# Transformer layer with recurrent time mixing, spatial gating and routed experts

A Trainium2 kernel in raw Bass, and a series of changes to it. Each change is traced through the code, then its result is given.

The kernel runs 512 tokens of width 1024 through a first half (normalisation, a spatial gating branch, a chunked recurrence over four chunks of 128 tokens with eight heads, an output projection and a router) and then through an expert stage that streams expert weights block by block. In the first half each engine has its own instruction stream: the sync queue loads tiles and weights, the tensor engine fills PSUM banks, the scalar and vector engines empty them, and GpSimd handles powers, slices and the head norm. The calls between `products(0)` and the last `outputs` run in hardware loops named `Fori`, and that last `outputs` is written out together with the output projection, the second norm and the router. SBUF buffers and PSUM banks are reused many times under different views, and inside a half the engines are ordered by named semaphores, most of them raised on completion and many awaited at counts computed from the chunk, head or tile index.

## The inputs

The reference program's inputs, by name, type and shape:

~~~text
x: float32 [1, 512, 1024]
norm1_g: float32 [1, 1024]
w_in: float32 [1, 1024, 2560]
sgu_ln_g: float32 [1, 512]
sgu_ln_b: float32 [1, 512]
sgu_w: float32 [1, 8, 128, 128]
sgu_b: float32 [1, 8, 128]
mu_rkv: float32 [1, 3, 512]
mu_wag: float32 [1, 3, 1024]
decay_w0: float32 [1, 512]
decay_w1: float32 [1, 1024, 64]
decay_w2: float32 [1, 64, 512]
iclr_a0: float32 [1, 512]
iclr_a1: float32 [1, 1024, 64]
iclr_a2: float32 [1, 64, 512]
gate_g1: float32 [1, 1024, 128]
gate_g2: float32 [1, 128, 512]
k_k: float32 [1, 512]
k_a: float32 [1, 512]
r_k: float32 [1, 8, 64]
lnx_g: float32 [1, 512]
lnx_b: float32 [1, 512]
w_out: float32 [1, 1024, 1024]
norm2_g: float32 [1, 1024]
router_w: float32 [1, 1024, 32]
router_b: float32 [1, 32]
moe_w1: float32 [1, 32, 1024, 2048]
moe_b1: float32 [1, 32, 2048]
moe_w2: float32 [1, 32, 1024, 1024]
moe_b2: float32 [1, 32, 1024]
final_g: float32 [1024]
~~~

## The kernel

This version passes the check below. Parts that the changes do not touch are left out, as marked.

~~~python
from contextlib import ExitStack
import numpy as np
import concourse.bass as bass
from concourse import mybir
ACT = mybir.ActivationFunctionType
ALU = mybir.AluOpType
AX_X = mybir.AxisListType.X
F32 = mybir.dt.float32
F32R = mybir.dt.float32r
I32 = mybir.dt.int32
U32 = mybir.dt.uint32
P = 128
D = 1024
T = 512
NT = T // P
KD = D // P
SG = 512
NF = SG // P
H = 8
HD = 64
C = P
LEVELS = 6
E = 32
TOPK = 4
NOVF = (T * TOPK) // (P + 1)
NB = E + NOVF
NT1 = NB + 1
FE = 2 * D
LIMIT = 7.0
ALPHA = 1.702
DECAY = float(np.exp(-0.5))
RMS_EPS = 1e-5
LN_EPS = 1e-5
LNX_EPS = 64e-5
# ... lines 35 to 40 left out
CST, NCST = columns(("ident", P), ("tri", 2 * C), ("mask", 4 * C), ("below", P), ("lev1", P),
                    ("ones", P), ("ident64", HD), ("head", NF * H), ("iota_e", E), ("iota_b", NT1),
                    ("iota_r", P), ("tok", NT), ("half", H * NT), ("over", E + 1), ("part", 1))
VEC, NVEC = columns(("norm1", KD), ("mu_rkv", 3 * NF), ("mu_wag", 3 * KD), ("a0", NF),
# ... lines 45 to 75 left out
    def __init__(self, eng, sem, base=0):
        self.eng, self.sem, self.base, self.n = eng, sem, base, 0
# ... lines 78 to 81 left out
def program(nc, a):
    with ExitStack() as whole:
        sems = {}
        def sem(name):
            if name not in sems:
                sems[name] = whole.enter_context(nc.semaphore(name))
            return sems[name]
        def sb(stack, name, shape, dt=F32):
            return stack.enter_context(nc.sbuf_tensor(name, shape, dt))
        PS = whole.enter_context(nc.psum_tensor("PS", [P, 8, 512], F32))
# ... lines 92 to 102 left out
        xn_dram = nc.dram_tensor("xn_rows", [T, D], F32, kind="Internal").ap()
        h_dram = nc.dram_tensor("h_rows", [T, D], F32, kind="Internal").ap()
        y_dram = nc.dram_tensor("y_rows", [NB * P, D], F32, kind="Internal").ap()
# ... lines 106 to 113 left out
def first_half(nc, st, a, sem, sb, PS, ring, cst, tok_of_row, slot_of, gate_of,
# ... lines 115 to 200 left out
    N_ACT_USES = 30
    def hN(j):
        return kkT[:, :, :].rearrange("p a b -> p (a b)")[:, (j % 2) * D:(j % 2 + 1) * D] if j < 2 else \
            icT[:, :, :].rearrange("p a b -> p (a b)")[:, (j % 2) * D:(j % 2 + 1) * D]
    def xN(j):
        return sgN[:, :, :].rearrange("p a b -> p (a b)")[:, (j % 2) * D:(j % 2 + 1) * D] if j < 2 else \
            rT[:, :, :].rearrange("p a b -> p (a b)")[:, (j % 2) * D:(j % 2 + 1) * D]
# ... lines 208 to 220 left out
        r_at[name] = route[:, at:at + n]
        at += n
    assert at <= KD * (T + 1)
    idxu = gateT[:, 0:NT * 8].bitcast(U32)
    def y_half(q):
        return PS[:, 5, 0:NF * HD] if q == 0 else PS[:, 6, 0:NF * HD]
    AB_BANKS = (3, 7, 6, 5)
    def at(j, first=0):
        return bass.ds(j * C + first, C)
    def xs_view(j):
        return kkT[:, :, :].rearrange("p a b -> p (a b)")[:, (j % 2) * D:(j % 2 + 1) * D]
    def sq_view(n):
        return x_t[:, :, :].rearrange("p a b -> p (a b)")[:, n * SG:(n + 1) * SG]
    kkr_wide = sq_view
    r_at["begun"] = kT[:, :, :].rearrange("p a b -> p (a b)")[:, 0:NT1 * E]
    def xsq():
        return sgN[:, 0:2, :].rearrange("p a b -> p (a b)")
    block = st.enter_context(nc.Block())
    def f(n):
        return n.rearrange("p (f c) -> p f c", f=NF)
    @block.sync
    def _(sp):
        sp.dma_start(vec[:, :], a["vec"]).then_inc(sem("vec_in"), 16)
        for j in range(2):
            sp.dma_start(x_t[:, j, :], x_rows[j]).then_inc(sem(f"x_in{j}"), 16)
        sp.dma_start(cst[:, :], a["cst"]).then_inc(sem("cst_in"), 16)
        sp.dma_start(lora_w, a["lora_1"].rearrange("(k p) n -> p k n", p=P)).then_inc(sem("lora_in"), 16)
        sp.dma_start(lora_w2[:, :], a["lora_w2"]).then_inc(sem("lora2_in"), 16)
        sp.dma_start(lora_a2[HD:P, :], a["iclr_a2"][0]).then_inc(sem("lora2_in"), 16)
        sp.dma_start(lora_g2[:, :], a["gate_g2"][0]).then_inc(sem("lora2_in"), 16)
        for j in range(2, NT):
            sp.wait_ge(sem("xs_done"), j - 1)
            sp.dma_start(x_t[:, j % 2, :], x_rows[j]).then_inc(sem(f"x_in{j % 2}"), 16)
        for k in range(KD):
            sp.dma_start(w_uv[:, k, :], w_in[:, k, 0:2 * SG]).then_inc(sem("w_uv_in"), 16)
        for k in range(KD):
            sp.dma_start(w_rkv[:, k, :], w_in[:, k, 2 * SG:5 * SG]).then_inc(sem("w_rkv_in"), 16)
        sp.dma_start(lev[:, :], a["lev"]).then_inc(sem("lev_in"), 16)
        sp.wait_ge(sem("filled"), 10 + 2 * NF)
        sp.dma_start(wsT, a["sgu_wT"]).then_inc(sem("ws_in"), 16)
        for i, name in enumerate(("sgu_ln_g", "sgu_ln_b")):
            sp.dma_start(ln_rows[:, i, :], a[name].broadcast_to([P, SG])).then_inc(sem("rows_in"), 16)
        for q in range(2):
            src = a["sgu_b"][0].rearrange("(f q) i -> q f i", q=2)[q].rearrange("(o f) i -> o f i", o=1)
            sp.dma_start(f(bs)[HD * q:HD * q + HD], src.broadcast_to([HD, NF, C])).then_inc(sem("bs_in"), 16)
        sp.wait_ge(sem("sgu_out"), NF)
        sp.dma_start(w_out, w_out_d).then_inc(sem("w_out_in"), 16)
        sp.wait_ge(sem("zeros"), 7)
        for b in range(E, NB):
            sp.dma_start(y_dram[b * P:(b + 1) * P, :].rearrange("p (a c) -> p a c", c=P),
                         blank[:, :].rearrange("p (o c) -> p o c", o=1).broadcast_to([P, D // P, P])).then_inc(sem("rows_out"), 16)
        sp.wait_ge(sem("kk_turned"), NF)
        for i, name in enumerate(("lnx_g", "lnx_b")):
            sp.dma_start(rows[:, i, :], a[name].broadcast_to([P, SG])).then_inc(sem("lnx_in"), 16)
        sp.dma_start(x_t[:, 0, :], x_rows[0]).then_inc(sem("x_in0"), 16)
        sp.wait_ge(sem("y"), NT)
        for q in range(2):
            sp.dma_start(bias_raw[q * E:(q + 1) * E, 0:FE], a["moe_b1"][0]).then_inc(sem("bias_in"), 16)
            sp.dma_start(bias_raw[q * E:(q + 1) * E, FE:FE + D], a["moe_b2"][0]).then_inc(sem("bias_in"), 16)
        sp.wait_ge(sem("y_gated"), NT)
        sp.dma_start(x_t[:, 1, :], x_rows[1]).then_inc(sem("x_in1"), 16)
        sp.wait_ge(sem("y_out"), NT)
        for k in range(6):
            sp.dma_start(ring[:, k, :], w1_rows[0, 0, k]).then_inc(sem(f"w_in{k}"), 16)
        for j in range(2, NT):
            sp.wait_ge(sem("h_done"), j - 1)
            sp.dma_start(x_t[:, j % 2, :], x_rows[j]).then_inc(sem(f"x_in{j % 2}"), 16)
        sp.wait_ge(sem("out_proj"), NT)
        for k in range(6, KD):
            sp.dma_start(ring[:, k, :], w1_rows[0, 0, k]).then_inc(sem(f"w_in{k}"), 16)
        for c in range(KD, 12):
            if c == 10:
                sp.wait_ge(sem("bias_lo"), 1)
            k = 2 * (c - KD)
            sp.dma_start(ring[:, c, :].rearrange("p (k f) -> p k f", k=2), w2_rows[0, 0, :, k:k + 2, :]).then_inc(sem("w2_first"), 16)
        for j in range(NT):
            sp.wait_ge(sem("xn_done"), j + 1)
            sp.dma_start(h_dram[j * P:(j + 1) * P, :], hN(j)).then_inc(sem("rows_out"), 16)
            sp.dma_start(xn_dram[j * P:(j + 1) * P, :], xN(j)).then_inc(sem("rows_out"), 16)
        sp.wait_ge(sem("rows_out"), 16 * (2 * NT + NOVF))
    @block.gpsimd
    def _(pool):
# ... lines 303 to 308 left out
        zeros(nc.gpsimd.memset(blank[:, :], 0.0))
        pool.wait_ge(sem("cst_in"), 16)
        half = cst[:, CST["half"]]
        for j in range(NT):
            pool.wait_ge(sem("ms"), j + 1)
            nc.gpsimd.tensor_tensor(rstd[:, j:j + 1], ss[:, j:j + 1], half[:, 0:1], ALU.pow).then_inc(sem("rstd"), 1)
            pool.wait_ge(sem("rstd"), j + 1)
        pool.wait_ge(sem("ws_in"), 16)
# ... lines 317 to 325 left out
        pool.wait_ge(sem("sgu_out"), NF)
        nc.gpsimd.tensor_copy(yT[:, 0:NF, :], uT).then_inc(sem("sgu_moved"), 1)
        pool.wait_ge(sem("sgu_moved"), 1)
        def slices(before):
            j = before + 1
            pool.wait_ge(sem("cw"), j)
            pool.sem_inc(sem("wait_only_pool"), 1)
            nc.gpsimd.tensor_copy(sgt, sgN[:, bass.ds(j, 1), :].rearrange("p a b -> p (a b)")).then_inc(sem("sliced"), 1)
            pool.wait_ge(sem("sliced"), before * 3 + 1)
            pool.wait_ge(sem("v_turned"), j)
            pool.sem_inc(sem("wait_only_pool"), 1)
            nc.gpsimd.tensor_copy(f(v_sl[:, :]), vT[:, :, at(j, 1)]).then_inc(sem("sliced"), 1)
            pool.wait_ge(sem("sliced"), before * 3 + 2)
            pool.wait_ge(sem("gate"), j)
            pool.sem_inc(sem("wait_only_pool"), 1)
            nc.gpsimd.tensor_copy(gsl[:, :], gateT[:, at(j)]).then_inc(sem("sliced"), 1)
            pool.wait_ge(sem("sliced"), before * 3 + 3)
        def norm(j):
            hd = lambda t: t.rearrange("p (h d) -> p h d", h=H)
# ... lines 345 to 352 left out
            step(nc.gpsimd.tensor_tensor(y_b, y_b, y3, ALU.add))
            pool.wait_ge(sem("gate_out"), j + 1)
            nc.gpsimd.tensor_tensor(y_b, y_b, g_sb[:, :], ALU.mult).then_inc(sem("y_gated"), 1)
            pool.wait_ge(sem("y_gated"), j + 1)
# ... lines 357 to 361 left out
        for j in range(NT):
            pool.wait_ge(sem("ms"), NT + j + 1)
            nc.gpsimd.tensor_tensor(rstd[:, j:j + 1], ss[:, j:j + 1], half[:, 0:1], ALU.pow).then_inc(sem("rstd"), 1)
            pool.wait_ge(sem("rstd"), NT + j + 1)
    @block.tensor
    def _(pe):
        pe.wait_ge(sem("cst_in"), 16)
        for j in range(NT):
            pe.wait_ge(sem("xs_done"), j + 1)
# ... lines 371 to 375 left out
        use = [0]
        def bank():
            u = use[0]
            use[0] += 1
            if u >= 6:
                pe.wait_ge(sem("emptied"), u - 5)
            return PS[:, u % 6, :]
        now, before = slice(1, T + 1), slice(0, T)
        pe.wait_ge(sem("lora_mixed"), 2)
        for m_ in range(2):
            out = bank()
            for k in range(KD):
                pe.matmul(out, lora_w[:, k, m_ * P:(m_ + 1) * P], hnT[:, k, now], start=(k == 0), stop=False)
                m = pe.matmul(out, lora_s[:, k, m_ * P:(m_ + 1) * P], hnT[:, k, before], start=False, stop=(k == KD - 1))
            m.then_inc(sem("filled"), 1)
        pe.wait_ge(sem("lora2_in"), 48)
        pe.wait_ge(sem("emptied"), 2)
        for n in range(NF):
            pe.matmul(bank(), lora_a2[HD:P, n * P:(n + 1) * P], ia[HD:P, :], start=True, stop=True).then_inc(sem("filled"), 1)
        for j in range(NT):
            pe.matmul(bank(), tw[:, j * P:(j + 1) * P], lora_w2[:, :], start=True, stop=True).then_inc(sem("filled"), 1)
        pe.wait_ge(sem("w_uv_in"), 16 * KD)
        for n in range(NF):
# ... lines 399 to 408 left out
        pe.wait_ge(sem("w_rkv_in"), 16 * KD)
        def log_decays(before=None):
            if before is None:
                pe.wait_ge(sem("emptied"), N_ACT_USES - 4)
                sg = sgN[:, 0, :]
            else:
                pe.wait_ge(sem("sliced"), before * 3 + 1)
                pe.wait_ge(sem("pq_out"), before * 2 + 2)
                sg = sgt
            for n in range(NF):
                m = pe.matmul(PS[:, n // 2, (n % 2) * 2 * C:(n % 2 + 1) * 2 * C], sg[:, n * P:(n + 1) * P],
                              cst[:, CST["tri"]], start=True, stop=True, skip_group_check=True)
            m.then_inc(sem("cw"), 1)
# ... lines 422 to 458 left out
        def level(j, l):
            b = 2 << l
            for g in range(2):
                pe.wait_ge(sem("t_done"), j * 2 * (LEVELS + 1) + 2 * l + g + 1)
                if l:
                    pe.wait_ge(sem("z_done"), j * 2 * LEVELS + 2 * l + g - 1)
                for h in range(4):
                    even = tb[:, 4 * g + h, :].rearrange("p (n t b) -> p n t b", t=2, b=b)[:, :, 0, :]
                    m = pe.matmul(PS[:, 2 + g, h * HD:(h + 1) * HD], am[:, 4 * g + h, 0:C], even,
                                  start=True, stop=True, skip_group_check=True)
                m.then_inc(sem("z"), 1)
            for g in range(2):
                pe.wait_ge(sem("z_done"), j * 2 * LEVELS + 2 * l + g + 1)
                if l:
                    pe.wait_ge(sem("u_done"), j * 2 * LEVELS + 2 * (l - 1) + g + 1)
                for h in range(4):
                    m = pe.matmul(PS[:, 2 + g, 256 + h * HD:256 + (h + 1) * HD], ub[:, 4 * g + h, :],
                                  z_b[:, g * 256 + h * HD:g * 256 + (h + 1) * HD], start=True, stop=True,
                                  skip_group_check=True)
                m.then_inc(sem("x"), 1)
            for g in range(2):
                pe.wait_ge(sem("t_done"), j * 2 * (LEVELS + 1) + 2 * (l + 1) + g + 1)
                for h in range(4):
                    m = nc.tensor.transpose(PS[:, 4 + g, h * P:(h + 1) * P], tb[:, 4 * g + h, :], ident)
                m.then_inc(sem("u"), 1)
        def products(j, before=None):
# ... lines 485 to 492 left out
            else:
                pe.wait_ge(sem("sliced"), before * 3 + 2)
                pe.wait_ge(sem("state_read"), j)
                turn(f(v_sl[:, :]), 4, "v_turned")
# ... lines 497 to 503 left out
            for n in range(NF):
# ... lines 505 to 508 left out
                if n >= 2:
                    pe.wait_ge(sem("am_done"), j * H + 2 * n - 2)
                b_first = f(b_t)
                for t, cols in ((b_first, slice(0, 2 * C)), (f(k_t), slice(2 * C, 4 * C))):
# ... lines 513 to 517 left out
                        if t is not b_first:
                            m.then_inc(sem("ab"), 1)
            def turn_inverse(g):
                pe.wait_ge(sem("u_init"), j * 2 + g + 1)
                for h in range(4):
                    m = nc.tensor.transpose(PS[:, 4 + g, h * P:(h + 1) * P], ub[:, 4 * g + h, :], ident)
                m.then_inc(sem("t_turned"), 1)
            pe.wait_ge(sem("turned_out"), j * 4 + 4)
            turn_inverse(0)
            pe.wait_ge(sem("prep"), j * 5 + 5)
            pe.wait_ge(sem("am_done"), j * H + 6)
            for n in range(NF):
                m = pe.matmul(PS[:, 7, 0:H], f(rk_t)[:, n, :], headrk[:, n * H:(n + 1) * H], start=(n == 0), stop=(n == NF - 1))
            m.then_inc(sem("bonus"), 1)
            if before is not None:
                pe.wait_ge(sem("sliced"), before * 3 + 3)
            pe.wait_ge(sem("am_done"), j * H + 7)
            pe.matmul(PS[:, 6, :], gateT[:, 0:C] if before is None else gsl[:, :], lora_g2[:, :],
                      start=True, stop=True).then_inc(sem("gate"), 1)
            pe.wait_ge(sem("am_done"), j * H + H)
            for h in range(H):
                m = pe.matmul(PS[:, 0, h * HD:(h + 1) * HD], am[:, h, 2 * C:3 * C], vNt[:, h * HD:(h + 1) * HD],
                              start=True, stop=True, skip_group_check=True)
            m.then_inc(sem("mv"), 1)
            turn_inverse(1)
            for l in range(2):
                level(j, l)
        def project_out(j):
            b = 2 * (j % 2)
            if j == 0:
                pe.wait_ge(sem("w_out_in"), 16)
                pe.wait_ge(sem("y_out"), NT - 1)
                pe.wait_ge(sem("pq_out"), 2 * NT)
            if j >= 2:
                pe.wait_ge(sem("h_done"), j - 1)
            if j == NT - 1:
                pe.wait_ge(sem("y_out"), NT)
            for n in range(2):
                for k in range(KD):
                    m = pe.matmul(PS[:, b + n, :], yT[:, k, j * P:(j + 1) * P], w_out[:, k, n * 512:(n + 1) * 512],
                                  start=(k == 0), stop=(k == KD - 1))
            m.then_inc(sem("out_proj"), 1)
        def outputs(j, last=False):
            for l in range(2, LEVELS):
                level(j, l)
            pe.wait_ge(sem("mv_out"), j + 1)
            for h in range(H):
                if h % 4 == 0:
                    pe.wait_ge(sem("u_done"), j * 2 * LEVELS + 2 * (LEVELS - 1) + h // 4 + 1)
                m = pe.matmul(PS[:, h // 4, (h % 4) * C:(h % 4 + 1) * C], ub[:, h, :], anv[:, h, :],
                              start=True, stop=True, skip_group_check=True)
                if h % 4 == 3:
                    m.then_inc(sem("pq"), 1)
            for n in range(NF):
                if n % 2 == 0:
                    pe.wait_ge(sem("pq_out"), j * 2 + n // 2 + 1)
                for bank_, width in ((2, C), (3, HD)):
                    for q in range(2):
                        p0, h = HD * q, 2 * n + q
                        rhs = am[:, h, C:2 * C] if bank_ == 2 else bN[:, h * HD:(h + 1) * HD]
                        m = pe.matmul(PS[p0:p0 + HD, bank_, n * width:(n + 1) * width], pq[:, h, 0:HD], rhs,
                                      start=True, stop=True, skip_group_check=True)
            m.then_inc(sem("gf"), 1)
            if not last:
                log_decays(j)
            else:
                project_out(0)
            pe.wait_ge(sem("gf_out"), j * 2 + 2)
            pe.wait_ge(sem("s0_ready"), j + 1)
            for n in range(NF if not last else 0):
                for part in range(3):
                    for q in range(2):
                        p0, h = HD * q, 2 * n + q
                        hv, nv = slice(h * HD, (h + 1) * HD), slice(n * HD, (n + 1) * HD)
                        lhs, rhs = ((bN[:, hv], pq[:, h, HD:2 * HD]), (kN[:, hv], vNt[:, hv]),
                                    (fT[p0:p0 + HD, nv], s0[p0:p0 + HD, nv]))[part]
                        m = pe.matmul(PS[p0:p0 + HD, 4, nv], lhs, rhs, start=(part == 0), stop=(part == 2), skip_group_check=True)
            if not last:
                m.then_inc(sem("state"), 1)
            pe.wait_ge(sem("gate_out"), j + 1)
            for h in range(H):
                n, p0, hv = h // 2, HD * (h % 2), slice(h * HD, (h + 1) * HD)
                yo = y_half(h % 2)[:, n * HD:(n + 1) * HD]
                pe.matmul(yo, am[:, h, C:2 * C], pq[:, h, HD:2 * HD], start=True, stop=False, skip_group_check=True)
                pe.matmul(yo, am[:, h, 3 * C:4 * C], vNt[:, hv], start=False, stop=False, skip_group_check=True)
                m = pe.matmul(yo, f(gT)[p0:p0 + HD, n, :], s0[p0:p0 + HD, n * HD:(n + 1) * HD],
                              start=False, stop=True, skip_group_check=True)
            m.then_inc(sem("y"), 1)
        def turn_y(j, bank=1):
            pe.wait_ge(sem("y_gated"), j + 1)
            for n in range(NF):
                m = nc.tensor.transpose(PS[:, bank, n * P:(n + 1) * P], y_b[:, n * P:(n + 1) * P], ident)
            m.then_inc(sem("y_turned"), 1)
        products(0)
        with pe.Fori(0, NT - 1) as j:
            outputs(j)
            products(j + 1, j)
            turn_y(j)
        outputs(NT - 1, last=True)
        def turn_xn(j):
            pe.wait_ge(sem("xn_done"), j + 1)
            if j:
                pe.wait_ge(sem("xnT_out"), j)
            for k in range(KD):
                m = nc.tensor.transpose(PS[:, 4 + k // 4, (k % 4) * P:(k % 4 + 1) * P], xN(j)[:, k * P:(k + 1) * P], ident)
            m.then_inc(sem("xn_turned"), 1)
        def logits(j):
            pe.wait_ge(sem("xnT_out"), j + 1)
            for k in range(KD):
                m = pe.matmul(PS[:, 7, j * E:(j + 1) * E], xnT[:, k, :], router_w[:, k, :],
                              start=(k == 0), stop=(k == KD - 1))
            m.then_inc(sem("logits"), 1)
        project_out(1)
        turn_y(NT - 1, bank=6)
        turn_xn(0)
        project_out(2)
        pe.wait_ge(sem("router_in"), 32)
        logits(0)
        turn_xn(1)
        project_out(3)
        logits(1)
        for j in range(2, NT):
            turn_xn(j)
# ... lines 641 to 650 left out
        pe.wait_ge(sem("ovf_b"), 1)
        pe.matmul(PS[:, 2, 0:E + 1], r_at["ovfB"][0:E, :], cst[0:E, CST["over"]], start=True, stop=True).then_inc(sem("ovf_sum"), 1)
        pe.wait_ge(sem("onehots"), 1)
        boh_tok = r_at["boh_tok"].rearrange("p (i b) -> p i b", i=16)
# ... lines 655 to 658 left out
    def _(act):
        for j in range(NT):
            act.wait_ge(sem(f"x_in{j % 2}"), 16 * (j // 2 + 1))
            if j:
                act.wait_ge(sem("sumsq"), j)
            nc.scalar.activation(xsq(), x_t[:, j % 2, :], ACT.Square, accum_out=ss[:, j:j + 1]).then_inc(sem("sumsq"), 1)
        use = [0]
        def filled():
# ... lines 667 to 672 left out
        nc.scalar.activation(ia[HD:P, :], b[HD:P, :], ACT.Copy).then_inc(sem("emptied"), 1)
        nc.scalar.activation(gateT[:, :], filled(), ACT.Sigmoid).then_inc(sem("emptied"), 1)
        for n in range(NF):
            nc.scalar.activation(icT[:, n, :], filled(), ACT.Sigmoid, bias=v("a0", 1, n)).then_inc(sem("emptied"), 1)
        for j in range(NT):
            nc.scalar.activation(sgN[:, j, :], filled(), ACT.Sigmoid).then_inc(sem("emptied"), 1)
# ... lines 679 to 682 left out
        for i in (1, 0, 2):
            for n in range(NF):
                nc.scalar.activation(pT[i][:, n, 1:T + 1], filled(), ACT.Copy).then_inc(sem("emptied"), 1)
        def exps(j, first=False):
            if not first:
                act.wait_ge(sem("prep"), j * 5)
# ... lines 689 to 695 left out
        def level(j, l):
            for g in range(2):
                act.wait_ge(sem("z"), j * 2 * LEVELS + 2 * l + g + 1)
                nc.scalar.activation(z_b[:, g * 256:(g + 1) * 256], PS[:, 2 + g, 0:256], ACT.Copy).then_inc(sem("z_done"), 1)
            for g in range(2):
                act.wait_ge(sem("u"), j * 2 * LEVELS + 2 * l + g + 1)
                nc.scalar.activation(ub[:, 4 * g:4 * g + 4, :].rearrange("p h t -> p (h t)"), PS[:, 4 + g, :], ACT.Copy).then_inc(sem("u_done"), 1)
        def products(j):
            act.wait_ge(sem("v_turned"), j + 1)
            act.wait_ge(sem("bonus_read"), j + 1)
            nc.scalar.activation(vNt, PS[:, 4, :], ACT.Copy).then_inc(sem("turned_out"), 1)
            for i, (dst, b) in enumerate(((anv[:, :, 0:HD], 2), (bN, 0), (kN, 1))):
                act.wait_ge(sem("turned"), j * 3 + i + 1)
                src = PS[:, b, :]
                if i == 0:
                    src = src.rearrange("p (h d) -> p h d", h=H)
                nc.scalar.activation(dst, src, ACT.Copy).then_inc(sem("turned_out"), 1)
            act.wait_ge(sem("mv"), j + 1)
            nc.scalar.activation(anv[:, :, HD:2 * HD], PS[:, 0, :].rearrange("p (h d) -> p h d", h=H), ACT.Copy).then_inc(sem("mv_out"), 1)
            for l in range(2):
                level(j, l)
        def outputs(j, last=False):
            for l in range(2, LEVELS):
                level(j, l)
                if l == 3:
                    act.wait_ge(sem("gate"), j + 1)
                    nc.scalar.activation(g_sb[:, :], PS[:, 6, :], ACT.Copy).then_inc(sem("gate_out"), 1)
            for i in range(2):
                act.wait_ge(sem("pq"), j * 2 + i + 1)
                nc.scalar.activation(pq[:, 4 * i:4 * i + 4, :].rearrange("p h t -> p (h t)"), PS[:, i, :], ACT.Copy).then_inc(sem("pq_out"), 1)
            if not last:
                exps(j + 1)
            act.wait_ge(sem("y_read"), j + 2)
            nc.scalar.activation(y2, y_b, ACT.Square).then_inc(sem("y_squared"), 1)
        def y_out(j, bank=1):
            act.wait_ge(sem("y_turned"), j + 1)
            nc.scalar.activation(yT[:, NF:2 * NF, at(j)], f(PS[:, bank, :]), ACT.Copy).then_inc(sem("y_out"), 1)
        exps(0, first=True)
        act.wait_ge(sem("sgu_moved"), 1)
        products(0)
        with act.Fori(0, NT - 1) as j:
            outputs(j)
            products(j + 1)
            y_out(j)
        outputs(NT - 1, last=True)
        act.wait_ge(sem("prep"), 5 * NT)
        act.wait_ge(sem("sliced"), 3 * (NT - 1))
        act.dma_start(norm2, a["norm2_g"].broadcast_to([P, D])).then_inc(sem("norm2_in"), 16)
        act.dma_start(router_w, a["router_w"].rearrange("l (k p) e -> (l p) k e", p=P)).then_inc(sem("router_in"), 16)
        act.dma_start(router_b, a["router_b"].broadcast_to([P, E])).then_inc(sem("router_in"), 16)
        act.wait_ge(sem("bias_one"), 1)
        nc.scalar.activation(bias[:, :], bias_raw, ACT.Copy).then_inc(sem("bias_hi"), 1)
        for j in range(NT):
            act.wait_ge(sem("h_done"), j + 1)
            nc.scalar.activation(xN(j), hN(j), ACT.Square, accum_out=ss[:, j:j + 1]).then_inc(sem("sumsq"), 1)
            if j == 0:
                y_out(NT - 1, bank=6)
        act.wait_ge(sem("gate_in"), 1)
        top = r_at["top"].rearrange("p (j t) -> p j t", j=NT)
        nc.scalar.activation(gate_of[:, :].rearrange("p (j k) -> p j k", j=NT), top[:, :, 0:TOPK], ACT.Exp).then_inc(sem("gate_exp"), 1)
    @block.vector
    def _(dve):
        step = Chain(dve, sem("dve_step"))
        dve.wait_ge(sem("cst_in"), 16)
        dve.wait_ge(sem("vec_in"), 16)
        def scale(j):
            dve.wait_ge(sem("rstd"), j + 1)
            if j >= 2:
                dve.wait_ge(sem("xT"), j - 1)
            nc.vector.tensor_scalar(xs_view(j), x_t[:, j % 2, :], rstd[:, j:j + 1], None, ALU.mult).then_inc(sem("xs_done"), 1)
        def evac(j):
            dve.wait_ge(sem("xT"), j + 1)
# ... lines 768 to 771 left out
        def mix_lora():
            dve.wait_ge(sem("lora_in"), 16)
            mw = v("mu_wag").rearrange("p (i k o) -> p i k o", i=3, o=1)
            for i, (lo, n) in enumerate(((0, HD), (HD, HD), (P, P))):
                step(nc.vector.tensor_tensor(lora_s[:, :, lo:lo + n], lora_w[:, :, lo:lo + n],
                                             mw[:, i].broadcast_to([P, KD, n]), ALU.mult))
            nc.vector.tensor_tensor(lora_w, lora_w, lora_s, ALU.subtract).then_inc(sem("lora_mixed"), 2)
        for j in range(NT):
            dve.wait_ge(sem("sumsq"), j + 1)
            nc.vector.tensor_scalar(ss[:, j:j + 1], ss[:, j:j + 1], 1.0 / D, RMS_EPS, ALU.mult, ALU.add).then_inc(sem("ms"), 1)
            scale(j)
            if j == 1:
# ... lines 784 to 815 left out
        for n in range(NF):
# ... lines 817 to 820 left out
            dve.wait_ge(sem("mix_read"), n + 1)
            nc.vector.tensor_tensor(uT[:, n, :], dT[:, 0, :], uT[:, n, :], ALU.mult).then_inc(sem("sgu_out"), 1)
            dve.wait_ge(sem("sgu_out"), n + 1)
            mix(0, n, 22)
# ... lines 825 to 854 left out
        def start_state(j):
            dve.wait_ge(sem("exps"), j * 4 + 4)
            nc.vector.tensor_copy(col(e_last), f(e_in)[:, :, C - 1:C]).then_inc(sem("e_last"), 1)
            dve.wait_ge(sem("e_last"), j + 1)
            nc.vector.tensor_tensor(f(s0[:, :]), f(sT[:, :]), col(e_m).broadcast_to([P, NF, HD]), ALU.mult).then_inc(sem("s0_ready"), 1)
        def grow(j, l):
            b = 2 << l
# ... lines 862 to 868 left out
        def products(j):
            step = Chain(dve, sem("dve_inverse"), j * 2)
            for h in range(H):
                dve.wait_ge(sem("ab"), j * H + h + 1)
                nc.vector.tensor_tensor(am[:, h, :], PS[:, AB_BANKS[h % 4], :], cst[:, CST["mask"]], ALU.mult).then_inc(sem("am_done"), 1)
                if h % 4 == 3:
                    g = h // 4
                    dve.wait_ge(sem("am_done"), j * H + h + 1)
                    u4 = ub[:, 4 * g:4 * g + 4, :]
                    l1 = cst[:, CST["lev1"]].rearrange("p (o t) -> p o t", o=1).broadcast_to([P, 4, C])
                    i1 = ident.rearrange("p (o t) -> p o t", o=1).broadcast_to([P, 4, C])
                    step(nc.vector.tensor_tensor(u4, am[:, 4 * g:4 * g + 4, 0:C], l1, ALU.mult))
                    nc.vector.tensor_tensor(u4, u4, i1, ALU.add).then_inc(sem("u_init"), 1)
            for g in range(2):
                dve.wait_ge(sem("t_turned"), j * 2 + g + 1)
                nc.vector.tensor_copy(tb[:, 4 * g:4 * g + 4, :].rearrange("p h t -> p (h t)"), PS[:, 4 + g, :]).then_inc(sem("t_done"), 1)
            for l in range(2):
                grow(j, l)
        OUT_STEPS = 5
        def outputs(j, last=False):
            step = Chain(dve, sem("dve_out"), j * OUT_STEPS)
            for l in range(2, LEVELS):
                grow(j, l)
            dve.wait_ge(sem("gf"), j + 1)
            i64 = cst[:, CST["ident64"]].rearrange("p (o t) -> p o t", o=1).broadcast_to([P, NF, HD])
            nc.vector.tensor_tensor(f(fT[:, :]), f(PS[:, 3, 0:NF * HD]), i64, ALU.add).then_inc(sem("gf_out"), 1)
            nc.vector.tensor_tensor(f(gT), f(PS[:, 2, :]), ar[:, :, 1, :], ALU.add).then_inc(sem("gf_out"), 1)
            dve.wait_ge(sem("bonus"), j + 1)
            nc.vector.tensor_tensor(hd(y3), hd(vNt), wide(PS[:, 7, 0:H]).broadcast_to([P, H, HD]), ALU.mult).then_inc(sem("bonus_read"), 1)
            if not last:
                dve.wait_ge(sem("gf_out"), j * 2 + 2)
                prepare(j + 1)
            if not last:
                dve.wait_ge(sem("state"), j + 1)
                nc.vector.tensor_tensor(f(sT[:, :]), f(PS[:, 4, 0:NF * HD]), col(e_last).broadcast_to([P, NF, HD]), ALU.mult).then_inc(sem("state_read"), 1)
            dve.wait_ge(sem("y"), j + 1)
            for q in range(2):
                step(nc.vector.tensor_reduce(halves(mean, 1)[:, q], y_half(q).rearrange("p (n d) -> p n d", n=NF), AX_X, ALU.add))
            step(nc.vector.tensor_scalar(mean, mean, 1.0 / HD, None, ALU.mult))
            for q in range(2):
                ins = nc.vector.tensor_tensor(halves(y_b, HD)[:, q], y_half(q).rearrange("p (n d) -> p n d", n=NF),
                                              halves(mean, 1)[:, q].broadcast_to([P, NF, HD]), ALU.subtract)
                step(ins) if q == 0 else ins.then_inc(sem("y_read"), 1)
            if not last:
                dve.wait_ge(sem("state_read"), j + 1)
                start_state(j + 1)
            dve.wait_ge(sem("y_squared"), j + 1)
            step(nc.vector.tensor_reduce(var, hd(y2), AX_X, ALU.add))
            nc.vector.tensor_scalar(var, var, 1.0 / HD, LNX_EPS, ALU.mult, ALU.add).then_inc(sem("lnx_var"), 1)
            assert step.n == OUT_STEPS, step.n
# ... lines 919 to 922 left out
        products(0)
        with dve.Fori(0, NT - 1) as j:
            outputs(j)
            products(j + 1)
        outputs(NT - 1, last=True)
        step = Chain(dve, sem("dve_step"), before)
        def norm2_rows(j):
            b = 2 * (j % 2)
            dve.wait_ge(sem("out_proj"), j + 1)
            dve.wait_ge(sem(f"x_in{j % 2}"), 16 * (j // 2 + 1 + 2))
            nc.vector.tensor_tensor(hN(j), PS[:, b:b + 2, :].rearrange("p a b -> p (a b)"), x_t[:, j % 2, :], ALU.add).then_inc(sem("h_done"), 1)
            dve.wait_ge(sem("sumsq"), NT + j + 1)
            nc.vector.tensor_scalar(ss[:, j:j + 1], ss[:, j:j + 1], 1.0 / D, RMS_EPS, ALU.mult, ALU.add).then_inc(sem("ms"), 1)
            dve.wait_ge(sem("rstd"), NT + j + 1)
            nc.vector.scalar_tensor_tensor(xN(j), hN(j), rstd[:, j:j + 1], norm2, ALU.mult, ALU.mult).then_inc(sem("xn_done"), 1)
        def xn_out(j):
            dve.wait_ge(sem("xn_turned"), j + 1)
            if j:
                dve.wait_ge(sem("logits"), j)
            nc.vector.tensor_copy(xnT.rearrange("p k t -> p (k t)"), PS[:, 4:6, :].rearrange("p a b -> p (a b)")).then_inc(sem("xnT_out"), 1)
# ... lines 943 to 945 left out
        dve.wait_ge(sem("prep"), 5 * NT)
        dve.wait_ge(sem("sliced"), 3 * (NT - 1))
        dve.wait_ge(sem("norm2_in"), 16)
        norm2_rows(0)
        dve.wait_ge(sem("bias_hi"), 1)
        low_half = slice(E, 2 * E)
        dve.wait_ge(sem("bias_one"), 1)
        nc.vector.tensor_tensor(bias[low_half, :], bias_raw[low_half, :], bias[low_half, :].bitcast(F32), ALU.subtract).then_inc(sem("bias_lo"), 1)
        norm2_rows(1)
        xn_out(0)
        norm2_rows(2)
        xn_out(1)
        norm2_rows(3)
        xn_out(2)
        xn_out(3)
        jk = lambda t, n: t.rearrange("p (j e) -> p j e", j=NT)
        logit, top, idxf = jk(r_at["logit"], E), jk(r_at["top"], 8), r_at["idxf"]
        dve.wait_ge(sem("logits"), NT)
        dve.wait_ge(sem("router_in"), 32)
        step(nc.vector.tensor_tensor(logit, jk(PS[:, 7, 0:NT * E], E),
                                     router_b.rearrange("p (o e) -> p o e", o=1).broadcast_to([P, NT, E]), ALU.add))
        for j in range(NT):
            step(nc.vector.max(top[:, j, :], logit[:, j, :]))
# ... lines 969 to 972 left out
        nc.vector.tensor_tensor(top[:, :, 0:TOPK], top[:, :, 0:TOPK],
                                t4[:, 0:NT].rearrange("p (j o) -> p j o", o=1).broadcast_to([P, NT, TOPK]), ALU.subtract).then_inc(sem("gate_in"), 1)
        oh = r_at["oh"].rearrange("p (i e) -> p i e", e=E)
        iota_e = cst[:, CST["iota_e"]].rearrange("p (o e) -> p o e", o=1).broadcast_to([P, 16, E])
        step(nc.vector.tensor_tensor(oh, idxf.rearrange("p (i o) -> p i o", o=1).broadcast_to([P, 16, E]), iota_e, ALU.is_equal))
        oh4 = r_at["oh"].rearrange("p (j k e) -> p j k e", j=NT, k=TOPK)
        m = jk(r_at["m"], E)
        step(nc.vector.tensor_tensor(m, oh4[:, :, 0], oh4[:, :, 1], ALU.add))
        step(nc.vector.tensor_tensor(m, m, oh4[:, :, 2], ALU.add))
        nc.vector.tensor_tensor(m, m, oh4[:, :, 3], ALU.add).then_inc(sem("mask_m"), 1)
        g16 = gate_of[:, :].rearrange("p (j k) -> p j k", j=NT)
        dve.wait_ge(sem("gate_exp"), 1)
        step(nc.vector.tensor_reduce(r_at["sm"], g16, AX_X, ALU.add))
        step(nc.vector.reciprocal(r_at["sr"], r_at["sm"]))
        step(nc.vector.tensor_tensor(g16, g16, r_at["sr"].rearrange("p (j o) -> p j o", o=1).broadcast_to([P, NT, TOPK]), ALU.mult))
        dve.wait_ge(sem("counts"), 1)
        cn = r_at["cntT"][0:E, :]
        step(nc.vector.tensor_copy(cn[:, 0:1], PS[0:E, 1, 0:1]))
        step(nc.vector.tensor_scalar(cn[:, 1:2], cn[:, 0:1], float(P), None, ALU.is_gt))
        for i in (2, 3):
            step(nc.vector.scalar_tensor_tensor(cn[:, i:i + 1], cn[:, 0:1], float(i * P), cn[:, i - 1:i], ALU.is_gt, ALU.add))
        nc.vector.tensor_scalar(r_at["ovfB"][0:E, :], ones[0:E, :], cn[:, 3:4], None, ALU.mult).then_inc(sem("ovf_b"), 1)
        rank = jk(r_at["rank"], E)
        step(nc.vector.tensor_copy(rank, jk(PS[:, 0, 0:NT * E], E)))
# ... lines 997 to 1043 left out
def experts(nc, st, a, sem, sb, PS, ring, cst, tok_of_row, slot_of, gate_of,
            sel_of_block, expert_of_block, fresh_block, n_blocks, bias, xn_dram, h_dram, y_dram, w1_rows, w2_rows):
    ident = cst[:, CST["ident"]]
    HL = 3
    CH = 12
# ... lines 1049 to 1070 left out
    def one(i):
        return slice(i, i + 1) if isinstance(i, int) else bass.ds(i, 1)
    block = st.enter_context(nc.Block())
    def load_count(eng, less=0):
        return eng.value_load(n_blocks[0:1, less:less + 1], min_val=E - 1 - less, max_val=NB - 1 - less)
    @block.sync
    def _(sp):
        n1 = load_count(sp)
        sp.wait_ge(sem("w2_first"), 64)
        def expert(i):
            return sp.value_load(expert_of_block[0:1, one(i)], min_val=0, max_val=E - 1)
        def fresh(i):
            return sp.value_load(fresh_block[0:1, one(i)], min_val=0, max_val=1)
        def load_w1(i, before):
            e = expert(i)
            with sp.If(fresh(i) != 0):
                for c in range(KD):
                    sp.wait_ge(sem("split"), before * CH + c + 1)
                    sp.dma_start(ring[:, c, :], w1_rows[0, one(e), c].rearrange("o p f -> (o p) f")).then_inc(sem(f"w_in{c}"), 16)
            with sp.Else():
                for c in range(KD):
                    sp.wait_ge(sem("split"), before * CH + c + 1)
                    sp.sem_inc(sem(f"w_in{c}"), 16)
        def load_w2(i, before):
            e = expert(i)
            with sp.If(fresh(i) != 0):
                for c in range(KD, CH):
                    sp.wait_ge(sem("split"), before * CH + c + 1)
                    k = 2 * (c - KD)
                    sp.dma_start(ring[:, c, :].rearrange("p (k f) -> p k f", k=2),
                                 w2_rows[0, one(e), :, k:k + 2, :].rearrange("o p k f -> (o p) k f")).then_inc(sem(f"w_in{c}"), 16)
            with sp.Else():
                for c in range(KD, CH):
                    sp.wait_ge(sem("split"), before * CH + c + 1)
                    sp.sem_inc(sem(f"w_in{c}"), 16)
        with sp.Fori(0, n1) as i0:
            load_w1(i0 + 1, i0)
            load_w2(i0, i0)
        load_w2(n1, n1)
        sp.wait_ge(sem("split"), n1 * CH + KD)
        for j in range(NT):
            sp.dma_start(h_rows[j], h_dram[j * P:(j + 1) * P, :]).then_inc(sem("h_in"), 16)
        sp.dma_start(final_g, a["final_g"].rearrange("(o d) -> o d", o=1).broadcast_to([P, D])).then_inc(sem("h_in"), 16)
        for j in range(NT):
            sp.wait_ge(sem("out_done"), j + 1)
            sp.dma_start(a["out"][0, j * P:(j + 1) * P, :], h_rows[j]).then_inc(sem("out_stored"), 16)
        sp.wait_ge(sem("out_stored"), 16 * NT)
# ... lines 1118 to 1187 left out
        def products(out, hi, lo, wh, wl, n_, stop):
            for x, w in ((hi, wh), (hi, wl), (lo, wh)):
                for q in range(n_):
                    m = pe.matmul(out[:, q * 512:(q + 1) * 512], x, w[:, q * 512:(q + 1) * 512], start=False,
                                  stop=stop and x is lo, skip_group_check=True)
            return m
# ... lines 1194 to 1258 left out
        def step(i, i_1):
            high(0, i)
            sigmoid(i_1)
            high(1, i)
            if not isinstance(i, int):
                out_rows(i1, i1 * CH + 2 * CH)
            for c in range(2, 7):
                high(c, i)
            a_high(i_1)
            for c in range(7, 11):
                high(c, i)
            x_high(i + 1)
            high(11, i)
# ... lines 1272 to 1347 left out
def features(x):
    return np.ascontiguousarray(x.reshape(-1, P).T)
def kernel(**inputs):
# ... lines 1351 to 1365 left out
    a = {n: nc.dram_tensor("in_" + n, v.shape, mybir.dt.from_np(v.dtype), kind="ExternalInput").ap() for n, v in arrays.items()}
    a["out"] = nc.dram_tensor("out_rows", [1, T, D], F32, kind="ExternalOutput").ap()
# ... lines 1368 to 1371 left out
~~~

## The check

Each version is built for the chip and then run in the instruction-level simulator with its race detector on. The run must end, and the outputs must be finite and agree with the reference within bounds. A version can fail by a data race (a PSUM bank conflict among them), a semaphore race, a deadlock, NaN or inf, wrong values, a read of memory that it has not written, or a refusal by the build. The simulator fills memory that was never written with NaN and refuses most reads of bytes that still belong to an earlier tile.

## Change 1, to the kernel above

~~~diff
--- before.py
+++ after.py
@@ -955,8 +955,8 @@
         xn_out(0)
         norm2_rows(2)
         xn_out(1)
+        xn_out(2)
         norm2_rows(3)
-        xn_out(2)
         xn_out(3)
         jk = lambda t, n: t.rearrange("p (j e) -> p j e", j=NT)
         logit, top, idxf = jk(r_at["logit"], E), jk(r_at["top"], 8), r_at["idxf"]
@@ -980,11 +980,6 @@
         step(nc.vector.tensor_tensor(m, oh4[:, :, 0], oh4[:, :, 1], ALU.add))
         step(nc.vector.tensor_tensor(m, m, oh4[:, :, 2], ALU.add))
         nc.vector.tensor_tensor(m, m, oh4[:, :, 3], ALU.add).then_inc(sem("mask_m"), 1)
-        g16 = gate_of[:, :].rearrange("p (j k) -> p j k", j=NT)
-        dve.wait_ge(sem("gate_exp"), 1)
-        step(nc.vector.tensor_reduce(r_at["sm"], g16, AX_X, ALU.add))
-        step(nc.vector.reciprocal(r_at["sr"], r_at["sm"]))
-        step(nc.vector.tensor_tensor(g16, g16, r_at["sr"].rearrange("p (j o) -> p j o", o=1).broadcast_to([P, NT, TOPK]), ALU.mult))
         dve.wait_ge(sem("counts"), 1)
         cn = r_at["cntT"][0:E, :]
         step(nc.vector.tensor_copy(cn[:, 0:1], PS[0:E, 1, 0:1]))
~~~

The change moves `xn_out(2)` ahead of `norm2_rows(3)` on the vector queue and removes the wait on `gate_exp` and the three steps that sum the gates, take reciprocals and scale `gate_of`. Two things are to be checked: whether the tensor engine can raise `xn_turned` to 3 before `norm2_rows(3)` has run, and whether `gate_of` holds gates normalised over each token's top experts when they are applied.

On the tensor queue `turn_xn(2)` stands behind `project_out(3)` and `logits(1)`. `project_out(3)` waits for `h_done` at 2, raised by `norm2_rows(1)`, and for `y_out` at `NT`. `logits(1)` waits for `xnT_out` at 2, from `xn_out(1)`, and `turn_xn(2)` waits for `xn_done` at 3, from `norm2_rows(2)`. On the vector queue these calls all precede the moved `xn_out(2)`, whose other wait, `logits` at 2, is met by `logits(1)`. So `xn_turned` reaches 3 without `norm2_rows(3)`.

`gate_of` is written by the scalar engine's `ACT.Exp` over `top[:, :, 0:TOPK]`, from which one number per token, `t4[:, 0:NT]`, has been subtracted. That leaves four raw exponentials. The removed steps summed them into `r_at["sm"]`, inverted the sum into `r_at["sr"]` and multiplied `g16` in place. A shift common to four exponentials cancels only in that division. No remaining printed line divides the gates, so `gate_of` reaches `experts` with gates that are not normalised, and every token's expert outputs are added with the wrong weight.

Verdict: it gives wrong values.

Result: the version gave wrong values.

~~~text
output 0 (1, 512, 1024): relative error 4.457e-01 (under 2e-2 is asked for); farthest at (0, 98, 785): 2.627138376235962 for 0.047136612236499786
~~~

## Change 2, to the kernel above

~~~diff
--- before.py
+++ after.py
@@ -929,7 +929,7 @@
         def norm2_rows(j):
             b = 2 * (j % 2)
             dve.wait_ge(sem("out_proj"), j + 1)
-            dve.wait_ge(sem(f"x_in{j % 2}"), 16 * (j // 2 + 1 + 2))
+            dve.wait_ge(sem(f"x_in{j % 2}"), 16 * (j // 2 + 2))
             nc.vector.tensor_tensor(hN(j), PS[:, b:b + 2, :].rearrange("p a b -> p (a b)"), x_t[:, j % 2, :], ALU.add).then_inc(sem("h_done"), 1)
             dve.wait_ge(sem("sumsq"), NT + j + 1)
             nc.vector.tensor_scalar(ss[:, j:j + 1], ss[:, j:j + 1], 1.0 / D, RMS_EPS, ALU.mult, ALU.add).then_inc(sem("ms"), 1)
@@ -955,8 +955,8 @@
         xn_out(0)
         norm2_rows(2)
         xn_out(1)
+        xn_out(2)
         norm2_rows(3)
-        xn_out(2)
         xn_out(3)
         jk = lambda t, n: t.rearrange("p (j e) -> p j e", j=NT)
         logit, top, idxf = jk(r_at["logit"], E), jk(r_at["top"], 8), r_at["idxf"]
~~~

The change lowers the `x_in` count that `norm2_rows` awaits by 16 for every `j`, and moves `xn_out(2)` ahead of `norm2_rows(3)`. Two things are to be checked: whether the new count is reached only after the second-pass load of `x_rows[j]` into `x_t` has landed, and whether `xn_turned` can reach 3 without anything that `norm2_rows(3)` produces.

`x_in1` receives four loads of 16: `x_rows[1]` brings it to 16, `x_rows[3]` to 32, the second-pass `x_rows[1]` to 48 and the second-pass `x_rows[3]` to 64. For j = 1 the expression `16 * (j // 2 + 2)` is 32, a count that the first pass already left there. The second-pass load of `x_rows[1]` is issued behind `sp.wait_ge(sem("y_gated"), NT)`, and only 48 marks its landing. The other wait, `out_proj` at 2, comes from `project_out(1)`, which awaits nothing that this load raises. So `norm2_rows(1)` can read `x_t[:, 1, :]` while the load writes it, a data race. The count is one load short for the other tiles too: tile 0's reload is issued far earlier, after `kk_turned`, with any further order for its read in lines left out, and tiles 2 and 3 come later on the vector queue.

`turn_xn(2)` follows `project_out(3)`, which needs `h_done` at 2, and `logits(1)`, which needs `xnT_out` at 2; it needs `xn_done` at 3 itself. `norm2_rows(1)`, `xn_out(1)` and `norm2_rows(2)` supply these, so the moved call closes no circle. The short count decides.

Verdict: it fails with a data race.

Result: the version failed with a data race.

~~~text
RaceCondition: Single-core race (core 0)
READ(x_t) without proper synchronization with prior op WRITE(x_t) that updates x_in1 to 48, but this READ only waited on x_in1 >= 32. The prior op is SDMA packets on HWDGE queue of SP (qSPDynamicHW) engines 0,1,2,3,4,5,6,7,8,9,10,11,12,13,14,15 (#55 on engine 0).
Prior Instruction I-115 :  SP DMACopy wait:S[y_gated]>=4 out=[dt.float32@x_t_set+1024:[[2048, 128], [1, 1024]]] in=[dt.float32@in_x_set+131072:[[1024, 128], [1, 1024]]] queue=qSPDynamicHW mode=Copy oob_is_err=True cce_op=AluOpType.bypass single_packet=False ant_dge_precooked=True  update:S[x_in1]+=16
[cut]
~~~

## Change 3, to the kernel above

~~~diff
--- before.py
+++ after.py
@@ -235,6 +235,8 @@
     r_at["begun"] = kT[:, :, :].rearrange("p a b -> p (a b)")[:, 0:NT1 * E]
     def xsq():
         return sgN[:, 0:2, :].rearrange("p a b -> p (a b)")
+    def xsq2():
+        return dT[:, :, :].rearrange("p a b -> p (a b)")
     block = st.enter_context(nc.Block())
     def f(n):
         return n.rearrange("p (f c) -> p f c", f=NF)
@@ -542,21 +544,6 @@
             turn_inverse(1)
             for l in range(2):
                 level(j, l)
-        def project_out(j):
-            b = 2 * (j % 2)
-            if j == 0:
-                pe.wait_ge(sem("w_out_in"), 16)
-                pe.wait_ge(sem("y_out"), NT - 1)
-                pe.wait_ge(sem("pq_out"), 2 * NT)
-            if j >= 2:
-                pe.wait_ge(sem("h_done"), j - 1)
-            if j == NT - 1:
-                pe.wait_ge(sem("y_out"), NT)
-            for n in range(2):
-                for k in range(KD):
-                    m = pe.matmul(PS[:, b + n, :], yT[:, k, j * P:(j + 1) * P], w_out[:, k, n * 512:(n + 1) * 512],
-                                  start=(k == 0), stop=(k == KD - 1))
-            m.then_inc(sem("out_proj"), 1)
         def outputs(j, last=False):
             for l in range(2, LEVELS):
                 level(j, l)
@@ -580,8 +567,12 @@
             m.then_inc(sem("gf"), 1)
             if not last:
                 log_decays(j)
-            else:
-                project_out(0)
+            pe.wait_ge(sem("gate_out"), j + 1)
+            for h in range(H):
+                n, hv = h // 2, slice(h * HD, (h + 1) * HD)
+                yo = y_half(h % 2)[:, n * HD:(n + 1) * HD]
+                pe.matmul(yo, am[:, h, C:2 * C], pq[:, h, HD:2 * HD], start=True, stop=False, skip_group_check=True)
+                pe.matmul(yo, am[:, h, 3 * C:4 * C], vNt[:, hv], start=False, stop=False, skip_group_check=True)
             pe.wait_ge(sem("gf_out"), j * 2 + 2)
             pe.wait_ge(sem("s0_ready"), j + 1)
             for n in range(NF if not last else 0):
@@ -594,14 +585,10 @@
                         m = pe.matmul(PS[p0:p0 + HD, 4, nv], lhs, rhs, start=(part == 0), stop=(part == 2), skip_group_check=True)
             if not last:
                 m.then_inc(sem("state"), 1)
-            pe.wait_ge(sem("gate_out"), j + 1)
             for h in range(H):
-                n, p0, hv = h // 2, HD * (h % 2), slice(h * HD, (h + 1) * HD)
-                yo = y_half(h % 2)[:, n * HD:(n + 1) * HD]
-                pe.matmul(yo, am[:, h, C:2 * C], pq[:, h, HD:2 * HD], start=True, stop=False, skip_group_check=True)
-                pe.matmul(yo, am[:, h, 3 * C:4 * C], vNt[:, hv], start=False, stop=False, skip_group_check=True)
-                m = pe.matmul(yo, f(gT)[p0:p0 + HD, n, :], s0[p0:p0 + HD, n * HD:(n + 1) * HD],
-                              start=False, stop=True, skip_group_check=True)
+                n, p0 = h // 2, HD * (h % 2)
+                m = pe.matmul(y_half(h % 2)[:, n * HD:(n + 1) * HD], f(gT)[p0:p0 + HD, n, :],
+                              s0[p0:p0 + HD, n * HD:(n + 1) * HD], start=False, stop=True, skip_group_check=True)
             m.then_inc(sem("y"), 1)
         def turn_y(j, bank=1):
             pe.wait_ge(sem("y_gated"), j + 1)
@@ -614,6 +601,17 @@
             products(j + 1, j)
             turn_y(j)
         outputs(NT - 1, last=True)
+        def project_out(j):
+            b = 2 * (j % 2)
+            if j >= 2:
+                pe.wait_ge(sem("h_done"), j - 1)
+            if j == NT - 1:
+                pe.wait_ge(sem("y_out"), NT)
+            for n in range(2):
+                for k in range(KD):
+                    m = pe.matmul(PS[:, b + n, :], yT[:, k, j * P:(j + 1) * P], w_out[:, k, n * 512:(n + 1) * 512],
+                                  start=(k == 0), stop=(k == KD - 1))
+            m.then_inc(sem("out_proj"), 1)
         def turn_xn(j):
             pe.wait_ge(sem("xn_done"), j + 1)
             if j:
@@ -627,8 +625,11 @@
                 m = pe.matmul(PS[:, 7, j * E:(j + 1) * E], xnT[:, k, :], router_w[:, k, :],
                               start=(k == 0), stop=(k == KD - 1))
             m.then_inc(sem("logits"), 1)
+        pe.wait_ge(sem("w_out_in"), 16)
+        pe.wait_ge(sem("y_out"), NT - 1)
+        project_out(0)
+        turn_y(NT - 1, bank=6)
         project_out(1)
-        turn_y(NT - 1, bank=6)
         turn_xn(0)
         project_out(2)
         pe.wait_ge(sem("router_in"), 32)
@@ -743,13 +744,15 @@
         act.dma_start(norm2, a["norm2_g"].broadcast_to([P, D])).then_inc(sem("norm2_in"), 16)
         act.dma_start(router_w, a["router_w"].rearrange("l (k p) e -> (l p) k e", p=P)).then_inc(sem("router_in"), 16)
         act.dma_start(router_b, a["router_b"].broadcast_to([P, E])).then_inc(sem("router_in"), 16)
+        y_out(NT - 1, bank=6)
         act.wait_ge(sem("bias_one"), 1)
         nc.scalar.activation(bias[:, :], bias_raw, ACT.Copy).then_inc(sem("bias_hi"), 1)
+        act.wait_ge(sem("y_out"), NT)
         for j in range(NT):
             act.wait_ge(sem("h_done"), j + 1)
-            nc.scalar.activation(xN(j), hN(j), ACT.Square, accum_out=ss[:, j:j + 1]).then_inc(sem("sumsq"), 1)
-            if j == 0:
-                y_out(NT - 1, bank=6)
+            if j:
+                act.wait_ge(sem("sumsq"), NT + j)
+            nc.scalar.activation(xsq2(), hN(j), ACT.Square, accum_out=ss[:, j:j + 1]).then_inc(sem("sumsq"), 1)
         act.wait_ge(sem("gate_in"), 1)
         top = r_at["top"].rearrange("p (j t) -> p j t", j=NT)
         nc.scalar.activation(gate_of[:, :].rearrange("p (j k) -> p j k", j=NT), top[:, :, 0:TOPK], ACT.Exp).then_inc(sem("gate_exp"), 1)
~~~

The change issues two of each head's three `y_half` matmuls earlier, in a separate loop, runs `project_out(0)` after `outputs`, moves the last `y_out` earlier, and squares into `dT`. Two things are to be checked: whether `dT` is wide enough and free when `xsq2()` is written, and whether every head's third matmul finds its `has_written` bits set in banks 5 and 6.

The printed reader of `dT` multiplies `dT[:, 0, :]` into `uT[:, n, :]`, so a row is `T` = 512 columns and the 1024 of `hN(j)` take two. That reader raises `sgu_out`, which the vector queue awaits at `n + 1`. Each square waits for `h_done` at `j + 1`, raised after the chunk loop, and for `sumsq` at `NT + j` when j > 0. The squares leave through `accum_out`, so this scratch alters no sum.

`y_half` puts heads 0, 2, 4, 6 in bank 5 and heads 1, 3, 5, 7 in bank 6, 64 columns each, on all 128 partitions. The Trainium skill (PSUM — Partial Sum Buffer) states that a starting matmul clears the `has_written` bits of the whole 2 KiB bank in the quadrants it writes. The early loop issues four `start=True` matmuls per bank, so each clears the bits of the heads before it. Afterwards only the columns of head 6 in bank 5 and head 7 in bank 6 have bits set.

The third matmul, `start=False`, therefore overwrites for heads 0 to 5. Those heads lose two of three products, and `y` is wrong.

Verdict: it gives wrong values.

Result: the version gave wrong values.

~~~text
output 0 (1, 512, 1024): relative error 3.274e-01 (under 2e-2 is asked for); farthest at (0, 359, 818): 1.575440764427185 for -0.44299158453941345
~~~

## Change 4, to the kernel above

~~~diff
--- before.py
+++ after.py
@@ -227,6 +227,8 @@
     AB_BANKS = (3, 7, 6, 5)
     def at(j, first=0):
         return bass.ds(j * C + first, C)
+    def x_tile(j):
+        return x_t[:, j, :] if j < 2 else icT[:, :, :].rearrange("p a b -> p (a b)")[:, (j - 2) * D:(j - 1) * D]
     def xs_view(j):
         return kkT[:, :, :].rearrange("p a b -> p (a b)")[:, (j % 2) * D:(j % 2 + 1) * D]
     def sq_view(n):
@@ -241,9 +243,10 @@
     @block.sync
     def _(sp):
         sp.dma_start(vec[:, :], a["vec"]).then_inc(sem("vec_in"), 16)
-        for j in range(2):
-            sp.dma_start(x_t[:, j, :], x_rows[j]).then_inc(sem(f"x_in{j}"), 16)
-        sp.dma_start(cst[:, :], a["cst"]).then_inc(sem("cst_in"), 16)
+        for j in range(NT):
+            sp.dma_start(x_tile(j), x_rows[j]).then_inc(sem(f"x_in{j}"), 16)
+            if j == 0:
+                sp.dma_start(cst[:, :], a["cst"]).then_inc(sem("cst_in"), 16)
         sp.dma_start(lora_w, a["lora_1"].rearrange("(k p) n -> p k n", p=P)).then_inc(sem("lora_in"), 16)
         sp.dma_start(lora_w2[:, :], a["lora_w2"]).then_inc(sem("lora2_in"), 16)
         sp.dma_start(lora_a2[HD:P, :], a["iclr_a2"][0]).then_inc(sem("lora2_in"), 16)
~~~

The change loads all four row tiles at the start, tiles 2 and 3 into `icT` under `x_in2` and `x_in3`, issues the `cst` load after the first, and keeps the later `x_t` loads. Two things are to be checked: whether the loads into `icT` are ordered before the scalar engine's writes there, and whether the `x_in0` and `x_in1` counts still match the tiles their waiters read.

`hN(j)` uses `icT` as two halves of `D` = 1024 columns, the halves that `x_tile(2)` and `x_tile(3)` fill. The scalar engine next writes `icT[:, n, :]` by `ACT.Sigmoid`, each time after `filled()`. The matmuls that raise `filled` stand behind `pe.wait_ge(sem("lora_mixed"), 2)`, and `mix_lora` raises that after `dve.wait_ge(sem("lora_in"), 16)`. The `lora_w` load follows the two `icT` loads on the sync queue, and all three have 128 rows outermost, so each runs on 16 engines. The Trainium skill (DMA: Bandwidth & Descriptors) states that an engine's semaphore increment lands only after every earlier write from that engine. Thus `lora_in` at 16 implies that both `icT` loads have landed, although no printed line waits for `x_in2` or `x_in3`.

The new loads of tiles 2 and 3 raise `x_in2` and `x_in3`. `x_in0` still counts `x_rows[0]`, `x_rows[2]`, then both again, giving 16, 32, 48 and 64; `x_in1` does the same for tiles 1 and 3. The scalar waits of 16 and 32 and the `norm2_rows` waits of 48 and 64 name the same `x_t` loads, and `cst_in` still receives its 16.

Verdict: it passes the check.

Result: the version passed the check.

## Change 5, to the kernel above

~~~diff
--- before.py
+++ after.py
@@ -235,6 +235,8 @@
     r_at["begun"] = kT[:, :, :].rearrange("p a b -> p (a b)")[:, 0:NT1 * E]
     def xsq():
         return sgN[:, 0:2, :].rearrange("p a b -> p (a b)")
+    def xsq2():
+        return dT[:, :, :].rearrange("p a b -> p (a b)")
     block = st.enter_context(nc.Block())
     def f(n):
         return n.rearrange("p (f c) -> p f c", f=NF)
@@ -542,21 +544,6 @@
             turn_inverse(1)
             for l in range(2):
                 level(j, l)
-        def project_out(j):
-            b = 2 * (j % 2)
-            if j == 0:
-                pe.wait_ge(sem("w_out_in"), 16)
-                pe.wait_ge(sem("y_out"), NT - 1)
-                pe.wait_ge(sem("pq_out"), 2 * NT)
-            if j >= 2:
-                pe.wait_ge(sem("h_done"), j - 1)
-            if j == NT - 1:
-                pe.wait_ge(sem("y_out"), NT)
-            for n in range(2):
-                for k in range(KD):
-                    m = pe.matmul(PS[:, b + n, :], yT[:, k, j * P:(j + 1) * P], w_out[:, k, n * 512:(n + 1) * 512],
-                                  start=(k == 0), stop=(k == KD - 1))
-            m.then_inc(sem("out_proj"), 1)
         def outputs(j, last=False):
             for l in range(2, LEVELS):
                 level(j, l)
@@ -580,8 +567,12 @@
             m.then_inc(sem("gf"), 1)
             if not last:
                 log_decays(j)
-            else:
-                project_out(0)
+            pe.wait_ge(sem("gate_out"), j + 1)
+            for h in range(H):
+                n, hv = h // 2, slice(h * HD, (h + 1) * HD)
+                yo = y_half(h % 2)[:, n * HD:(n + 1) * HD]
+                pe.matmul(yo, am[:, h, C:2 * C], pq[:, h, HD:2 * HD], start=True, stop=False, skip_group_check=True)
+                pe.matmul(yo, am[:, h, 3 * C:4 * C], vNt[:, hv], start=False, stop=False, skip_group_check=True)
             pe.wait_ge(sem("gf_out"), j * 2 + 2)
             pe.wait_ge(sem("s0_ready"), j + 1)
             for n in range(NF if not last else 0):
@@ -614,6 +605,17 @@
             products(j + 1, j)
             turn_y(j)
         outputs(NT - 1, last=True)
+        def project_out(j):
+            b = 2 * (j % 2)
+            if j >= 2:
+                pe.wait_ge(sem("h_done"), j - 1)
+            if j == NT - 1:
+                pe.wait_ge(sem("y_out"), NT)
+            for n in range(2):
+                for k in range(KD):
+                    m = pe.matmul(PS[:, b + n, :], yT[:, k, j * P:(j + 1) * P], w_out[:, k, n * 512:(n + 1) * 512],
+                                  start=(k == 0), stop=(k == KD - 1))
+            m.then_inc(sem("out_proj"), 1)
         def turn_xn(j):
             pe.wait_ge(sem("xn_done"), j + 1)
             if j:
@@ -627,8 +629,11 @@
                 m = pe.matmul(PS[:, 7, j * E:(j + 1) * E], xnT[:, k, :], router_w[:, k, :],
                               start=(k == 0), stop=(k == KD - 1))
             m.then_inc(sem("logits"), 1)
+        pe.wait_ge(sem("w_out_in"), 16)
+        pe.wait_ge(sem("y_out"), NT - 1)
+        project_out(0)
+        turn_y(NT - 1, bank=6)
         project_out(1)
-        turn_y(NT - 1, bank=6)
         turn_xn(0)
         project_out(2)
         pe.wait_ge(sem("router_in"), 32)
@@ -743,13 +748,15 @@
         act.dma_start(norm2, a["norm2_g"].broadcast_to([P, D])).then_inc(sem("norm2_in"), 16)
         act.dma_start(router_w, a["router_w"].rearrange("l (k p) e -> (l p) k e", p=P)).then_inc(sem("router_in"), 16)
         act.dma_start(router_b, a["router_b"].broadcast_to([P, E])).then_inc(sem("router_in"), 16)
+        y_out(NT - 1, bank=6)
         act.wait_ge(sem("bias_one"), 1)
         nc.scalar.activation(bias[:, :], bias_raw, ACT.Copy).then_inc(sem("bias_hi"), 1)
+        act.wait_ge(sem("y_out"), NT)
         for j in range(NT):
             act.wait_ge(sem("h_done"), j + 1)
-            nc.scalar.activation(xN(j), hN(j), ACT.Square, accum_out=ss[:, j:j + 1]).then_inc(sem("sumsq"), 1)
-            if j == 0:
-                y_out(NT - 1, bank=6)
+            if j:
+                act.wait_ge(sem("sumsq"), NT + j)
+            nc.scalar.activation(xsq2(), hN(j), ACT.Square, accum_out=ss[:, j:j + 1]).then_inc(sem("sumsq"), 1)
         act.wait_ge(sem("gate_in"), 1)
         top = r_at["top"].rearrange("p (j t) -> p j t", j=NT)
         nc.scalar.activation(gate_of[:, :].rearrange("p (j k) -> p j k", j=NT), top[:, :, 0:TOPK], ACT.Exp).then_inc(sem("gate_exp"), 1)
~~~

The change adds an early loop of two `y_half` matmuls per head before the retained full loop, runs `project_out(0)` after `outputs`, moves the last `y_out` earlier, and squares into `dT`. Two things are to be checked: whether each head's sum in banks 5 and 6 holds every product exactly once when `y` is raised, and whether `dT` is wide enough and free when `xsq2()` is written.

The early loop waits for `gate_out` at `j + 1`, so bank 6 has been copied into `g_sb`. Bank 5 was emptied too, because the `pq` matmuls waited for the last `u_done` of both groups. The loop leaves partial sums there, and no printed reader touches `y_half` before `y`. The retained loop then opens each head with a `start=True` matmul, which overwrites that head's 64 columns, and adds the other two products at once, before the next head's start clears bits in the bank. Each sum therefore holds its three products once when the last matmul raises `y`.

A row of `dT` matches `uT[:, n, :]`, 512 columns, and two rows make the 1024 of `hN(j)`. Each square follows `act.wait_ge(sem("y_out"), NT)`, which depends on `y_gated` at `NT`, so GpSimd has finished the chunks. It also follows `h_done`, raised by the vector queue after its chunk loop. Squares are separated by `sumsq` at `NT + j`, and only `accum_out` is used. `project_out(0)` needs `y_out` at 3, which the loop supplies, so the earlier last `y_out` blocks nothing.

Verdict: it passes the check.

Result: the version passed the check.

## Change 6, to the kernel above

~~~diff
--- before.py
+++ after.py
@@ -385,8 +385,10 @@
         for m_ in range(2):
             out = bank()
             for k in range(KD):
-                pe.matmul(out, lora_w[:, k, m_ * P:(m_ + 1) * P], hnT[:, k, now], start=(k == 0), stop=False)
-                m = pe.matmul(out, lora_s[:, k, m_ * P:(m_ + 1) * P], hnT[:, k, before], start=False, stop=(k == KD - 1))
+                pe.matmul(out, lora_s[:, k, m_ * P:(m_ + 1) * P], hnT[:, k, before], start=(k == 0), stop=False)
+            pe.wait_ge(sem("lora_mixed"), 1)
+            for k in range(KD):
+                m = pe.matmul(out, lora_w[:, k, m_ * P:(m_ + 1) * P], hnT[:, k, now], start=False, stop=(k == KD - 1))
             m.then_inc(sem("filled"), 1)
         pe.wait_ge(sem("lora2_in"), 48)
         pe.wait_ge(sem("emptied"), 2)
@@ -542,7 +544,7 @@
             turn_inverse(1)
             for l in range(2):
                 level(j, l)
-        def project_out(j):
+        def project_out(j, halves=(0, 1)):
             b = 2 * (j % 2)
             if j == 0:
                 pe.wait_ge(sem("w_out_in"), 16)
@@ -552,7 +554,7 @@
                 pe.wait_ge(sem("h_done"), j - 1)
             if j == NT - 1:
                 pe.wait_ge(sem("y_out"), NT)
-            for n in range(2):
+            for n in halves:
                 for k in range(KD):
                     m = pe.matmul(PS[:, b + n, :], yT[:, k, j * P:(j + 1) * P], w_out[:, k, n * 512:(n + 1) * 512],
                                   start=(k == 0), stop=(k == KD - 1))
~~~

The change runs all `lora_s` matmuls of a bank before its `lora_w` matmuls, with a wait on `lora_mixed` between, and gives `project_out` a `halves` argument defaulting to both. Two things are to be checked: whether `lora_s` and `lora_w` are final before the matmuls that read them, and whether each bank's sum opens with its only `start` and keeps all sixteen products.

`mix_lora` writes `lora_s` in three vector steps, then runs `nc.vector.tensor_tensor(lora_w, lora_w, lora_s, ALU.subtract)`, whose completion adds 2 to `lora_mixed`. That instruction reads all of `lora_s` and is the last to write `lora_w`. The tensor engine still executes `pe.wait_ge(sem("lora_mixed"), 2)` ahead of the `m_` loop, so both operands are final before the first `lora_s` matmul. The added wait asks for 1 on a semaphore already at 2, and it passes at once.

`bank()` is called once per `m_`, so all of a pass's matmuls write one bank: 128 partitions by 512 columns. The first loop issues eight matmuls on `hnT[:, k, before]`, and only k = 0 has `start=True`; that one sets the bits of every column. The second loop issues eight on `hnT[:, k, now]`, all `start=False`, so each adds. Sixteen products are summed, and `filled` is raised by the last of them. Matmuls start and complete in program order, so that increment covers the bank.

Every printed `project_out` call passes only `j`, so `halves` stays `(0, 1)`, and `out_proj` is still raised after the second half.

Verdict: it passes the check.

Result: the version passed the check.
